# A change to a kernel

A Trainium2 kernel in Tile. Each change is traced through the code before it is run; then its result is given, and at the end why.

## The inputs

From the reference program:

~~~python
D_MODEL = 1024
BATCH = 1
SEQ = 2048
DEPTH = 1
DEC_BATCH = 1
DEC_SEQ = 2048
PAST_LEN = 128
HEAD_DIM = 64
N_HEADS = 8
N_KV_HEADS = 2
Q_PER_KV = N_HEADS // N_KV_HEADS
ATTN_WIDTH = N_HEADS * HEAD_DIM
KV_WIDTH = N_KV_HEADS * HEAD_DIM
N_FGROUPS = 8
FGROUP_DIM = 64
F_WIDTH = N_FGROUPS * FGROUP_DIM
MIX_WIDTH = ATTN_WIDTH + F_WIDTH
IN_WIDTH = ATTN_WIDTH + 2 * KV_WIDTH + ATTN_WIDTH + F_WIDTH + F_WIDTH
PLE_DIM = 256
GRID_W = 64
Q_BLOCK = 128
ROPE_THETA = 10000.0
EPS = 1e-6
kernel_name = "hybrid_gqa_fnet_encoder"
_drawn_inputs = setup_inputs
def setup_inputs(seed: int = 0) -> dict:
    key = jax.random.key(seed)
    ks = jax.random.split(key, 16)
    f32 = jnp.float32
    nrm = lambda k, shape, s: jax.random.normal(k, shape, f32) * s
    return {
        "x_prompt": nrm(ks[0], (BATCH, SEQ, D_MODEL), 1.0),
        "x_sample": nrm(ks[1], (DEC_BATCH, DEC_SEQ, D_MODEL), 1.0),
        "p_prompt": nrm(ks[2], (DEPTH, BATCH, SEQ, PLE_DIM), 1.0),
        "p_sample": nrm(ks[3], (DEPTH, DEC_BATCH, DEC_SEQ, PLE_DIM), 1.0),
        "g_norm": 1.0 + nrm(ks[4], (DEPTH, D_MODEL), 0.02),
        "w_in": nrm(ks[5], (DEPTH, D_MODEL, IN_WIDTH), D_MODEL ** -0.5),
        "g_q": 1.0 + nrm(ks[6], (DEPTH, HEAD_DIM), 0.02),
        "g_k": 1.0 + nrm(ks[7], (DEPTH, HEAD_DIM), 0.02),
        "w_fmix": nrm(ks[8], (DEPTH, N_FGROUPS, FGROUP_DIM, FGROUP_DIM), FGROUP_DIM ** -0.5),
        "w_out": nrm(ks[9], (DEPTH, MIX_WIDTH, D_MODEL), MIX_WIDTH ** -0.5),
        "g_ple": 1.0 + nrm(ks[10], (DEPTH, D_MODEL), 0.02),
        "w_ple_gate": nrm(ks[11], (DEPTH, D_MODEL, D_MODEL), D_MODEL ** -0.5),
        "w_ple": nrm(ks[12], (DEPTH, PLE_DIM, D_MODEL), PLE_DIM ** -0.5),
        "g_final": 1.0 + nrm(ks[13], (D_MODEL,), 0.02),
    }
def setup_inputs(seed=0):
    import zlib
    import numpy as np
    out = dict(_drawn_inputs(seed))
    spreads = {}
    factors = {'g_norm': 7.738,
     'g_q': 8.0,
     'g_k': 8.0,
     'g_ple': 64.0,
     'g_final': 7.503,
     'p_prompt': 2.987,
     'p_sample': 2.979,
     'w_ple_gate': 4.461,
     'w_ple': 2.982}
    for name, (base, spread) in spreads.items():
        noise = np.random.default_rng([zlib.crc32(name.encode()), seed]).standard_normal(out[name].shape)
        drawn = base * np.exp(spread * noise) if base else spread * noise
        out[name] = __import__('jax').numpy.asarray(drawn.astype(out[name].dtype))
    for name, factor in factors.items():
        out[name] = (out[name] * factor).astype(out[name].dtype)
    return out
~~~

## The kernel

This version passes the check below. Parts that the changes do not touch are left out, as marked.

~~~python
import math
from contextlib import ExitStack
import numpy as np
import concourse.bass as bass
import concourse.tile as tile
import concourse.bass_isa as bass_isa
from concourse import mybir
F32 = mybir.dt.float32
F16 = mybir.dt.float16
I32 = mybir.dt.int32
AF = mybir.ActivationFunctionType
ALU = mybir.AluOpType
AX = mybir.AxisListType
PSUM = bass.MemoryType.PSUM
SEQ = 2048
DM = 1024
NT = 16
# ... lines 18 to 20 left out
W_EXP = 14
QK_EXP = 9
V_SC = 2.0 ** -18
K_ONE = 2.0 ** 12
CAP = 5.0
# ... lines 26 to 32 stand in the diff
FP = 2
RATE = 1.15
FIRST, SLOW = 30, 0.85
# ... lines 36 to 40 left out
_E = mybir.EngineType
ALL = {_E.PE, _E.Activation, _E.DVE, _E.Pool, _E.SP}
# ... lines 43 to 56 left out
def shape_constants():
    f = np.float32
    order = token_order()
    inv = (f(10000.0) ** (-np.arange(16, dtype=f) / f(16))).astype(f)
# ... lines 61 to 81 left out
        mm = 128 - m if conj else m
        i, slot = (0, 1) if mm == 64 else (groups[g].index(mm), 0)
# ... lines 84 to 105 left out
    sc = 1.0 / math.sqrt(2048 * 64)
    m12 = np.stack([np.cos(a), np.sin(a)], 1) * sc
    m12 = np.concatenate([m12, m12], -1)
    ident = np.eye(128)
    return dict(
        c_rope=np.ascontiguousarray(rope),
# ... lines 112 to 114 left out
        c_m12=np.ascontiguousarray(m12.astype(f)),
        c_ident=ident.astype(f),
    )
class Build:
    def __init__(self, ctx, tc, a, y):
# ... lines 120 to 122 left out
        ep = ctx.enter_context
        self.const = ep(tc.tile_pool(name="const", bufs=1))
        self.st = ep(tc.tile_pool(name="st", bufs=2))
        self.psF = ep(tc.tile_pool(name="psF", bufs=3, space=PSUM))
# ... lines 127 to 133 stand in the diff
        self.kTd = [d(f"kTd{s}", (2, 128, NT, 2, 128), F16) for s in range(2)]
        self.vd = [d(f"vd{s}", (2, 128, NT, 64), F32) for s in range(2)]
        self.gd = [d(f"gd{s}", (128, NT, 512), F32) for s in range(2)]
# ... lines 137 to 143 stand in the diff
        self.nx += 1
        if self.psX is not None and self.nx % 8 < 5:
            return self.psX.tile([128, 512], F32, name="ps_x")
        return self.psF.tile([128, 512], F32, name="ps_f")
    def defer(self, fn, first=False):
        if self.dq is None:
# ... lines 150 to 155 left out
        (self.d1 if first else self.dq).append(go)
# ... lines 157 to 168 left out
        for _ in range(min(n, len(self.slow))):
# ... lines 170 to 180 left out
    def after(self, ticket, more=0):
        while self.dq is not None and (ticket[0] is None or self.nflush <= ticket[0] + more):
            yield None
    def keep(self, name, shape, dt=F32):
        return self.const.tile(shape, dt, name=name, tag=name)
    def rsqrt(self, x, n, u="", e=None, st=None):
        st = st or self.st
        e = e or self.nc.vector
        tl = lambda m: st.tile([128, n], F32, name=f"rs{u}{n}_{m}", tag=f"rs{u}{n}_{m}", bufs=2)
# ... lines 190 to 208 left out
    def pow2(self, name, m, exp):
        nc, st = self.nc, self.st
        mm = st.tile([128, 1], F32, name="p2_mm")
        nc.gpsimd.partition_all_reduce(mm[:], m, 128, bass_isa.ReduceOp.max)
        return self.pow2_all(name, mm, exp)
    def pow2_all(self, name, mm, exp):
# ... lines 215 to 219 left out
        s = self.keep(name + "_s", [128, 1])
        i = self.keep(name + "_i", [128, 1])
# ... lines 222 to 225 left out
    def scaled(self, name, ap, f):
        t = self.keep(name, [128, 1])
        self.nc.vector.tensor_scalar(out=t[:], in0=ap, scalar1=f, scalar2=None, op0=ALU.mult)
        return t
    def mul1(self, name, a, b):
# ... lines 231 to 252 stand in the diff
                m2 = st.tile([128, 8], F32, name="w_m2")
                nc.vector.tensor_tensor(out=m2[:], in0=mx[:], in1=g[:], op=ALU.mult)
                mx = m2
            m1 = st.tile([128, 1], F32, name="w_m1")
            nc.vector.tensor_reduce(out=m1[:], in_=mx[:], op=ALU.max, axis=AX.X, apply_absolute_value=True)
            mm = st.tile([128, 1], F32, name="p2_mm")
            nc.gpsimd.partition_all_reduce(mm[:], m1[:], 128, bass_isa.ReduceOp.max)
            yield 0.0
            s, i = self.pow2_all("w_" + name, mm, W_EXP)
            self.sc[name] = i
            if g is not None:
                gs = st.tile([128, 8], F32, name="w_gs")
                nc.vector.tensor_scalar(out=gs[:], in0=g[:], scalar1=s[:], scalar2=None, op0=ALU.mult)
# ... lines 266 to 279 stand in the diff
        def load(j):
            if j < 2 * nk:
                sl[j] = pool.tile([128, 512], F32, name="w_st", tag="w2k", bufs=self.nw2k)
                nc.sync.dma_start(sl[j][:, :cols], src[j % nk * 128:(j % nk + 1) * 128, :])
        for j in range(ahead):
            load(j)
            yield
        mx = st.tile([128, 8], F32, name="w_mx")
        for k in range(nk):
            load(k + ahead)
            self.defer(lambda w=sl.pop(k), k=k: nc.vector.tensor_reduce(
                out=mx[:, k:k + 1], in_=w[:, :cols], op=ALU.max, axis=AX.X, apply_absolute_value=True))
            yield
        f = [None] * nk
        def scale():
# ... lines 295 to 322 left out
        src = [self.a[n].rearrange("a o (t r) d -> r (a o t) d", t=NT) for n in ("p_prompt", "p_sample")]
        self.ptd = nc.dram_tensor("ptd", (2 * NT, 128, 4, 128), F16, kind="Internal").ap()
        self.pb = self.keep("pb", [128, 2 * NT])
        tl = {}
        def load(i):
            if i < NT:
                tl[i] = pool.tile([128, 2, 256], F32, name="p_in", tag="w2k", bufs=self.nw2k)
                j = 2 * i % NT
                nc.sync.dma_start(tl[i][:], src[2 * i // NT][:, j:j + 2, :])
# ... lines 332 to 357 left out
    def mm(self, ps, lhs, rhs, n=512, ks=8):
        i = 0
        for k in range(ks):
            for ia, ib in SPLIT3:
                self.nc.tensor.matmul(ps, lhs(ia, k), rhs(ib, k), start=(i == 0), stop=(i == 3 * ks - 1))
                i += 1
            if k + 1 < ks:
                yield 3 * n / 2400
        yield 3 * n / 2400
    def load_dft1x(self, pool, dma):
        self.dft1x = pool.tile([128, 2, 128], F32, name="dft1x", bufs=1)
        for i in range(2):
            dma(self.dft1x[:, i], self.a["c_dft1"][i])
    def setup(self, tmp):
        nc, a = self.nc, self.a
        self.gn = self.keep("gn", [128, 8])
        self.gp = self.keep("gp", [128, 8])
        nc.gpsimd.dma_start(self.gn[:], a["g_norm"].rearrange("o (k p) -> p (o k)", p=128))
        nc.gpsimd.dma_start(self.gp[:], a["g_ple"].rearrange("o (k p) -> p (o k)", p=128))
        self.gb = {}
# ... lines 378 to 389 stand in the diff
        nc.gpsimd.dma_start(self.ident[:], a["c_ident"])
    def setup2(self, tmp):
        nc, a, st = self.nc, self.a, self.st
        self.gqk = []
        for n in ("g_q", "g_k"):
            gb = self.gb[n]
            m = st.tile([128, 1], F32, name="g_m")
            nc.vector.tensor_reduce(out=m[:], in_=gb[:], op=ALU.max, axis=AX.X, apply_absolute_value=True)
            s, i = self.pow2_all(n, m, QK_EXP)
            self.sc[n] = i
            ns = self.scaled(n + "_n", s[:], -1.0)
            t = tmp.tile([128, 128], F32, name=n + "_t")
            nc.vector.tensor_scalar(out=t[:, :64], in0=gb[:], scalar1=s[:], scalar2=None, op0=ALU.mult)
            for d in range(4):
                src = d ^ 1
# ... lines 405 to 421 stand in the diff
            self.inv(n)
        for n in ("q", "kv"):
            t = self.mul1("sq_" + n, self.sc["inv_" + n][:], self.sc["inv_" + n][:])
            self.sc["ms_" + n] = self.scaled("ms_" + n, t[:], 1.0 / HD)
        t = self.mul1("qk_i", self.sc["g_q"][:], self.sc["g_k"][:])
        self.sc["s_scale"] = self.scaled("s_scale", t[:], HD ** -0.5)
# ... lines 428 to 438 stand in the diff
    def scales3(self):
        for n in ("pg0", "pg1"):
            self.sc["h_" + n] = self.scaled("h_" + n, self.sc[n][:], 0.5 / U_SC)
        for n in ("wp0", "wp1"):
            h = self.scaled("h_" + n, self.sc[n][:], 0.5 * 2.0 ** -W_EXP)
            self.sc["p_" + n] = self.keep("p_" + n, [128, 2 * NT])
            self.nc.vector.tensor_scalar(out=self.sc["p_" + n][:], in0=self.pb[:], scalar1=h[:], scalar2=None,
                                         op0=ALU.mult)
# ... lines 447 to 467 stand in the diff
                nc.sync.dma_start(x[:], self.xrow(s, c * CH + tt))
                X.setdefault(i, []).append(x)
        def sq_u(i):
            SU[i] = st.tile([128, CH], F32, name="n_su", bufs=3)
            for tt in range(CH):
                j = P.tile([128, 2 * DM], F16, name="jk", tag="sq", bufs=1)
                nc.scalar.activation(j[:, :DM], X[i][tt][:], AF.Square, accum_out=SU[i][:, tt:tt + 1])
        def square_z(i):
            sq = P.tile([128, CH, 10, 64], F32, name="sq", tag="sq", bufs=1)
            nc.scalar.activation(sq[:], Z[i][0][:], AF.Square)
            return sq
        def newton(iq, iu, sq):
            ms = P.tile([128, 11 * CH], F32, name="n_ms", bufs=2)
            q, u = ms[:, :10 * CH].rearrange("p (t h) -> p t h", t=CH), ms[:, 10 * CH:]
            if sq is not None:
                ss = P.tile([128, CH, 10], F32, name="q_ss", bufs=2)
                nc.vector.tensor_reduce(out=ss[:], in_=sq[:], op=ALU.add, axis=AX.X)
                for m, sl, _, _ in heads:
                    nc.vector.tensor_scalar(out=q[:, :, sl], in0=ss[:, :, sl], scalar1=self.sc["ms_" + m][:],
                                            scalar2=EPS, op0=ALU.mult, op1=ALU.add)
            else:
                nc.vector.memset(ms[:, :10 * CH], 1.0)
            if iu is not None:
                nc.vector.tensor_scalar(out=u, in0=SU.pop(iu)[:], scalar1=1.0 / DM / U_SC ** 2,
                                        scalar2=EPS / U_SC ** 2, op0=ALU.mult, op1=ALU.add)
            else:
                nc.vector.memset(u, 1.0)
            r = self.rsqrt(ms[:], 11 * CH, "q", st=P)
            if iu is not None:
                R[iu] = r[:, 10 * CH:]
            if sq is not None:
                rq = r[:, :10 * CH].rearrange("p (t h) -> p t h", t=CH)
                rs = P.tile([128, CH, 10], F32, name="q_rs", bufs=2)
                for m, sl, _, _ in heads:
                    nc.vector.tensor_scalar(out=rs[:, :, sl], in0=rq[:, :, sl], scalar1=self.sc["inv_" + m][:],
                                            scalar2=None, op0=ALU.mult)
                return rs
        def hi_u(i):
            HL[i] = []
            for tt in range(CH):
                hl = PU.tile([128, 2, DM], F16, name="hl", bufs=2)
                nc.scalar.activation(hl[:, 0, :], X[i][tt][:], AF.Copy, scale=R[i][:, tt:tt + 1])
                HL[i].append(hl)
        def lo_u(i, tt):
            s, c = steps[i]
            if tt == 0:
                U[i] = P.tile([128, CH, 2, 8, 128], F16, name="uc", bufs=3)
            uc = U[i]
            hl = HL[i][tt]
            nc.vector.scalar_tensor_tensor(out=hl[:, 1, :], in0=X[i][tt][:], scalar=R[i][:, tt:tt + 1],
                                           in1=hl[:, 0, :], op0=ALU.mult, op1=ALU.subtract)
            self.transpose_hl(hl, uc[:, tt])
            if tt == 1:
                del X[i], HL[i], R[i]
        def mm_q(i, tt):
# ... lines 523 to 528 stand in the diff
            if tt == 0:
# ... lines 530 to 540 stand in the diff
            def late():
                nc.vector.tensor_reduce(out=self.vmax[s][:, t:t + 1], in_=pkv[:, 128:256], op=ALU.max, axis=AX.X,
                                        apply_absolute_value=True)
                stores_next.append(lambda: nc.sync.dma_start(
# ... lines 545 to 550 stand in the diff
            T1[i] = t1 = P.tile([128, CH, 10, 64], F32, name="t1", bufs=2)
            rt = RT[i]
            for _, sl, nh, g in heads:
                nc.gpsimd.tensor_tensor(out=t1[:, :, sl, :], in0=qn[:, :, sl, :],
                                        in1=rt[:, g, :, 0:64].unsqueeze(2).to_broadcast([128, CH, nh, 64]),
                                        op=ALU.mult)
            del Z[i]
        def rope_q(i):
            qn, t1, rt = QN.pop(i), T1[i], RT.pop(i)
            t2 = P.tile([128, CH, 10, 64], F32, name="t2", bufs=1)
            r5 = lambda ap: ap.rearrange("p h (a b c) -> p h a b c", a=2, b=2)
            for _, sl, nh, g in heads:
# ... lines 563 to 570 left out
        def hi_q(i):
            t1 = T1[i]
# ... lines 573 to 580 left out
        def lo_q(i):
            s, c = steps[i]
            t1 = T1.pop(i)
            qs, ks = QS.pop(i)
            nc.vector.tensor_tensor(out=qs[:, :, :, 1, :], in0=t1[:, :, 0:8, :], in1=qs[:, :, :, 0, :], op=ALU.subtract)
            for tt in range(CH):
# ... lines 587 to 597 left out
                stores_next.append(st_)
        def sweep_part(us):
            while us > 0 and sweeps:
                try:
                    us -= next(sweeps[0])
                    if done:
                        done.append(True)
                        if len(done) % NBF == 0:
# ... lines 606 to 617 stand in the diff
            if ok(i - 1):
                load_rope(i - 1)
            stores, stores_next = stores_next, []
            for f in stores:
                f()
            del stores[:]
            if ok(i + 3):
                sq_u(i + 3)
            sq = square_z(i - 1) if ok(i - 1) else None
            if ok(i - 1):
                VL.pop((i - 1, 1))()
# ... lines 629 to 632 left out
            rs = None
            if ok(i - 1) or ok(i + 2):
                rs = newton(i - 1 if ok(i - 1) else None, i + 2 if ok(i + 2) else None, sq)
# ... lines 636 to 642 stand in the diff
                hi_u(i + 2)
                for tt in range(CH):
                    lo_u(i + 2, tt)
            if ok(i + 4):
                load_x(i + 4, 1)
            if ok(i - 2):
# ... lines 649 to 658 stand in the diff
                self.drain(bg)
                for f in stores_next:
                    f()
# ... lines 662 to 697 stand in the diff
    def sweep_f(self, s, c, uc, pool, W):
# ... lines 699 to 723 stand in the diff
        w2k = lambda n, k=512: pool.tile([128, 512], F32, name=n, tag="w2k", bufs=self.nw2k)
        n = CH * 128
        for r in range(4):
            ps = self.bank()
            yield from self.mm(ps[:, :n], lambda b, k: W["ga"][:, b, k, r * 128:(r + 1) * 128],
                               lambda b, k: uc[:, :, b, k, :], n)
            gt = w2k("gat")
            def more(r=r, gt=gt):
                nc.vector.tensor_reduce(out=self.tmax[s][:, c * 4 + r:c * 4 + r + 1], in_=gt[:, :n], op=ALU.max,
                                        axis=AX.X, apply_absolute_value=True)
                nc.gpsimd.dma_start(self.agd[s][1, r * 128:(r + 1) * 128, c * n:(c + 1) * n], gt[:, :n])
            self.silu2(gt[:, :n], ps[:, :n], self.sc["h_ga"], w2k("th"), more)
# ... lines 736 to 742 left out
    def fourier2(self, s, pool, hook=lambda: None):
        nc = self.nc
        w2k = lambda n: pool.tile([128, 512], F32, name=n, tag="w2k", bufs=self.nw2k)
# ... lines 746 to 772 left out
        def mix(t, fT, fx):
# ... lines 774 to 786 left out
            def both():
                for y in range(2):
                    nc.vector.tensor_tensor(out=fo[y][:], in0=ps[:], in1=fo[1][:],
                                            op=ALU.subtract if y else ALU.add)
                    nc.gpsimd.tensor_tensor(out=fo[y][:], in0=fo[y][:], in1=GF.pop((t, y))[:], op=ALU.mult)
            def fin():
                for y in range(2):
                    nc.vector.tensor_reduce(out=self.fmax[s][:, 2 * t + y:2 * t + y + 1], in_=fo[y][:], op=ALU.max,
                                            axis=AX.X, apply_absolute_value=True)
# ... lines 796 to 801 left out
        nc.sync.dma_start(cx[:], self.a["c_dft2x"])
        for t in range(FP):
# ... lines 804 to 810 stand in the diff
            g, c = [G.pop((t, i)) for i in range(2)], C.pop(t)
            fT = pool.tile([128, 4, 2, 128], F32, name="fT", bufs=2)
            fx = None
            for i in range(2):
                ps = self.bank()
# ... lines 816 to 818 left out
                nc.scalar.activation(fT[:, :, :, 64 * i:64 * i + 64], ps[:].rearrange("p (r y d) -> p r y d", r=4, y=2),
                                     AF.Copy, scale=self.sc["h_gf"][:])
# ... lines 821 to 823 left out
                u = next(prev, None)
                if u is not None:
                    yield u
            if t == 0:
                fx = pool.tile([128, 4, 128], F32, name="fx", bufs=1)
                ps = self.bank()
# ... lines 830 to 832 left out
                nc.scalar.activation(fx[:], ps[:].rearrange("p (r d) -> p r d", r=4), AF.Copy,
                                     scale=self.sc["h_gf"][:])
                yield 0.86
# ... lines 836 to 850 stand in the diff
            a, b = [[(s, kv, t) for t in range(NT)] for kv in range(2)]
            head, tail = (a[:LAG], []) if s else ([], b[NT - LAG:])
            a, b = a[len(head):], b[:NT - len(tail)]
            mix = sorted([((i + 0.5) / len(a), 0, x) for i, x in enumerate(a)] +
                         [((i + 0.5) / len(b) + 1e-3, 1, x) for i, x in enumerate(b)])
            units += head + [x for _, _, x in mix] + tail
        return units
    def attention(self, kvp):
# ... lines 859 to 862 left out
        kt, vt, Q, P, O, MX, ACC, AT, M4 = {}, {}, {}, {}, {}, {}, {}, {}, {}
# ... lines 864 to 872 left out
        def load_q(u):
            s, kv, t = units[u]
            q1, q2 = [(pool if u > 1 else kvp).tile([128, 4, 128], F16, name=f"q{b}" if u > 1 else f"q{b}_0",
                                                    bufs=3 if u > 1 else 2) for b in (1, 2)]
            src = self.qTd[s][t][:, 4 * kv:4 * kv + 4, :]
# ... lines 878 to 880 left out
        def scores(u, j):
            s, kv, t = units[u]
            q1, q2 = Q[u]
            P[u, j] = p = pool.tile([128, 2, 512], F32, name="p32", bufs=P32)
# ... lines 885 to 944 left out
            at = pool.tile([128, 2, 128], F32, name="at", bufs=2)
# ... lines 946 to 1013 left out
        mm = st.tile([128, 4], F32, name="mx4r")
# ... lines 1015 to 1022 left out
        sc, inv = self.pow2_all(f"mix{s}", b, W_EXP)
# ... lines 1024 to 1026 left out
        sc = []
        yield from self.after(self.defer(lambda: sc.append(self.mix_max(s))), 1)
        yield from self.after(self.defer(lambda: out.append(self.mix_scale(s, sc[0]))))
    def outp(self, pool0, ow, open_pool):
# ... lines 1031 to 1033 left out
        X, M, PT, HT, IN, TK, TM = ({} for _ in range(7))
        ok = lambda t: 0 <= t < N2
        def load(t):
            ag = pool0.tile([128, 3, 4, 128], F32, name="ag", bufs=1)
            IN[t] = ag
            d = self.agd[t // NT].rearrange("a (k p) c -> a p k c", p=128)[:, :, :, t % NT * 128:(t % NT + 1) * 128]
            return [
                lambda: nc.sync.dma_start(ag[:, 0], d[0]),
                lambda: nc.sync.dma_start(ag[:, 2], d[1]),
                lambda: nc.sync.dma_start(ag[:, 1].rearrange("p k q -> p (k q)"), self.fod[t // NT][t % NT]),
                *[lambda: None] * PAD,
                lambda: TM.update({t: self.defer(lambda: nc.gpsimd.tensor_tensor(
                    out=ag[:, 0], in0=ag[:, 0], in1=ag[:, 2], op=ALU.mult))}),
            ]
        def load_x(t):
            X[t] = pool.tile([128, DM], F32, name="h", bufs=4)
            nc.sync.dma_start(X[t][:], self.xrow(t // NT, t % NT))
# ... lines 1051 to 1095 left out
                sq = pool.tile([128, DM], F16, name="sq", bufs=1)[:]
# ... lines 1097 to 1143 left out
        first = load(0)
# ... lines 1145 to 1155 left out
        for t in range(N2 + 2):
# ... lines 1157 to 1172 left out
            if ok(t - 1):
                yield from along(out3(t - 1, 0), pr)
            if ok(t):
                yield from self.after(TK[t])
# ... lines 1177 to 1181 left out
                    t4 = out4(t - 2, r)
                yield us
            if ok(t - 1):
# ... lines 1185 to 1190 stand in the diff
                yield from self.after(t3)
                load_x(t + 1)
                yield from pr
                yield from self.after(tm.pop())
    def drain(self, g):
        for _ in g:
            pass
    def interleave(self, att, fill, total, steps):
        budget, done, n, live = 0.0, 0.0, float(steps), True
        self.dq = []
        for share in att:
            if n > 0:
                budget += max(total - done - budget, 0.0) / n * share
# ... lines 1204 to 1219 left out
    def run(self):
        nc, tc, a = self.nc, self.tc, self.a
        w_in = a["w_in"][0]
        cols = dict(q=(0, 512), kv=(512, 768), ga=(768, 1280), f=(1280, 1792), gf=(1792, 2304))
        pool = lambda n, b=1, **k: tc.tile_pool(name=n, bufs=b, reuse_waits="tile", **k)
        w_stack = ExitStack()
        with pool("psA", 5, space=PSUM) as self.psX, pool("A", side="right") as A:
            with pool("A1", side="right") as A1:
                u_stack = ExitStack()
                AU = u_stack.enter_context(pool("AU", side="right"))
                def early():
                    u_stack.close()
# ... lines 1232 to 1268 stand in the diff
                        yield from self.weight_far(f"wo{n}", a["w_out"][0][:, c], 512, None, A1)
# ... lines 1270 to 1284 stand in the diff
        self.psO = att_stack.enter_context(pool("psO", 1, space=PSUM))
        fill_stack = ExitStack()
        def att():
            yield self.atts.send(AP)
            yield from self.atts
        def fill():
            self.nw2k = NW
            C0 = fill_stack.enter_context(pool("C0", side="right"))
            with pool("B", side="right") as B:
                self.bd = B.tile([128, 2, 4, 128], F32, name="bd")
                nc.sync.dma_start(self.bd[:], self.bdd)
# ... lines 1296 to 1298 left out
                        w = pool.tile([128, 2, 8, 512], F16, name="w_" + n, tag="w16")
# ... lines 1300 to 1302 left out
                wl = [lambda n=n, k=k, p=p: wload(n, k, p)
                      for n, p in (("wo0", WP), ("wo1", WP), ("pg0", WP1), ("pg1", WP)) for k in range(4)]
                self.WF.clear()
                def hook(n=1):
                    for _ in range(n):
                        if wl:
                            wl.pop(0)()
                yield from self.fourier2(0, B, hook)
                out, go = self.outp(C0, ow, lambda: fill_stack.enter_context(pool("C", side="right"))), None
                for us in self.fourier2(1, B, hook):
                    go = go or next(out)
                    yield us
                hook(16)
            while not go:
# ... lines 1317 to 1323 stand in the diff
        att_stack.close()
        with pool("psD", 5, space=PSUM) as self.psX:
            self.drain(f)
        fill_stack.close()
        w_stack.close()
    def out_consts(self, pool):
# ... lines 1330 to 1332 left out
        return (wp, gfin), [lambda n=n: nc.sync.dma_start(wp[n][:], self.wd[f"wp{n}"]) for n in range(2)] + [
            lambda: nc.sync.dma_start(gfin[:], a["g_final"].rearrange("(o d) -> o d", o=1).to_broadcast([128, DM]))]
_INS = ["x_prompt", "x_sample", "p_prompt", "p_sample", "g_norm", "w_in", "g_q", "g_k", "w_fmix", "w_out",
# ... lines 1336 to 1340 left out
def arrange(inputs):
    order = token_order().reshape(-1)
    src = {n: np.ascontiguousarray(inputs[n]) for n in _INS}
    for n in ("x_prompt", "x_sample", "p_prompt", "p_sample"):
        src[n] = np.ascontiguousarray(src[n][..., order, :])
# ... lines 1346 to 1351 left out
def kernel(**inputs):
# ... lines 1353 to 1356 left out
    src = arrange(inputs)
# ... lines 1358 to 1365 left out
~~~

## The check

Each version is built for the chip and then run in the instruction-level simulator with its race detector on. The run must end, and the outputs must be finite and agree with the reference within bounds. A version can fail by a data race, a semaphore race, a deadlock, NaN or inf, wrong values, a read of memory that it has not written, or a refusal by the build. The simulator fills memory that was never written with NaN and refuses most reads of bytes that still belong to an earlier tile. Tile gives a tile its slot at its first write; tiles of one tag take their slots in the order in which the code first writes them, while other ready work may be reordered; a deadlock over slots is found when the kernel is built. The race detector takes semaphore waits and drains, with what follows from them, as order. Queue order serves between TensorE's matmuls and transposes, except in the row-tile case below; on another engine it does not order a compute instruction's write after an earlier compute instruction's read, whatever the distance. It also counts as data races, when nothing orders them, two engines on one PSUM bank and 32-partition quadrant, reads included; two matmuls from different row tiles of one tiling mode into one bank and quadrant; and two Pool instructions in which different Q7 cores both read or both write the same 16 partitions, the cores being counted from each operand's start partition. A wait on an engine's compute instruction covers its earlier compute instructions. Most reads of SBUF or PSUM bytes last written under another tensor's name are refused, padding included.

## Change 1, to the kernel above

~~~diff
--- before.py
+++ after.py
@@ -26,7 +26,6 @@
 FILL = 755.0
 AHEAD = 13
 PVG = 4
-NBG = 20
 NBF = 5
 NW = 14
 AH = 2
@@ -127,7 +126,7 @@
         self.psX, self.nx = None, 0
         self.dq, self.d1, self.nflush, self.bg = None, [], 0, iter(())
         self.slow, self.passed, self.step = [], set(), 0
-        self.nw2k = 9
+        self.nw2k = 10
         self.sc = {}
         d = lambda n, s, t: nc.dram_tensor(n, s, t, kind="Internal").ap()
         self.qTd = [d(f"qTd{s}", (NT, 128, 8, 128), F16) for s in range(2)]
@@ -137,7 +136,6 @@
         self.gfd = [d(f"gfd{s}", (NT, 128, 512), F32) for s in range(2)]
         self.fod = [d(f"fod{s}", (NT, 128, 512), F32) for s in range(2)]
         self.agd = [d(f"agd{s}", (2, 512, SEQ), F32) for s in range(2)]
-        self.roped = d("roped", (128, 2, NT, 128), F32)
         self.bdd = d("bdd", (128, 2, 4, 128), F32)
         self.wd = {}
     def bank(self):
@@ -231,22 +229,21 @@
         t = self.keep(name, [128, 1])
         self.nc.vector.tensor_tensor(out=t[:], in0=a, in1=b, op=ALU.mult)
         return t
-    def weights(self, blocks, pool, tag, bufs):
+    def weights(self, blocks, stage, ahead):
         nc, st = self.nc, self.st
         sl = {}
-        def load(b, k):
-            if b < len(blocks):
-                _, src, cols, _, _ = blocks[b]
-                w = pool.tile([128, 512], F32, name="w_st", tag=tag, bufs=bufs)
-                nc.sync.dma_start(w[:, :cols], src[k * 128:(k + 1) * 128, :])
-                sl[b, k] = w
-        for k in range(8):
-            load(0, k)
-        yield 0.0
+        def load(i):
+            if i < 8 * len(blocks):
+                _, src, cols, _, _ = blocks[i // 8]
+                sl[i] = stage(i % 8, cols)
+                nc.sync.dma_start(sl[i], src[i % 8 * 128:(i % 8 + 1) * 128, :])
+        for i in range(ahead):
+            load(i)
+            yield "loaded" if i == 7 else 0.0
         for b, (name, src, cols, g, dest) in enumerate(blocks):
             mx = st.tile([128, 8], F32, name="w_mx")
             for k in range(8):
-                nc.vector.tensor_reduce(out=mx[:, k:k + 1], in_=sl[b, k][:, :cols], op=ALU.max, axis=AX.X,
+                nc.vector.tensor_reduce(out=mx[:, k:k + 1], in_=sl[8 * b + k], op=ALU.max, axis=AX.X,
                                         apply_absolute_value=True)
                 yield 0.0
             if g is not None:
@@ -266,14 +263,14 @@
             dest = dest()
             yield 0.0
             for k in range(8):
-                w = sl.pop((b, k))
+                w = sl.pop(8 * b + k)
                 f = gs[:, k:k + 1] if g is not None else s[:]
-                nc.scalar.activation(dest[:, 0, k, :], w[:, :cols], AF.Copy, scale=f)
-                nc.vector.scalar_tensor_tensor(out=dest[:, 1, k, :], in0=w[:, :cols], scalar=f, in1=dest[:, 0, k, :],
+                nc.scalar.activation(dest[:, 0, k, :], w, AF.Copy, scale=f)
+                nc.vector.scalar_tensor_tensor(out=dest[:, 1, k, :], in0=w, scalar=f, in1=dest[:, 0, k, :],
                                                op0=ALU.mult, op1=ALU.subtract)
                 del w
-                load(b + 1, k)
-                yield 0.0
+                load(8 * b + k + ahead)
+                yield "split" if k == 7 else 0.0
     def weight_far(self, name, src, cols, g, pool):
         nc, st = self.nc, self.st
         sl, ahead, nk = {}, AH, src.shape[0] // 128
@@ -378,12 +375,6 @@
         for n in ("g_q", "g_k"):
             self.gb[n] = tmp.tile([128, 64], F32, name="b_" + n)
             nc.gpsimd.dma_start(self.gb[n][:], a[n].to_broadcast([128, 64]))
-        self.m12 = tmp.tile([64, 2, 128], F32, name="m12")
-        nc.gpsimd.dma_start(self.m12[:], a["c_m12"])
-        self.wfm = tmp.tile([64, 8, 64], F32, name="wfm")
-        nc.gpsimd.dma_start(self.wfm[:], a["w_fmix"].rearrange("o g c d -> c (o g) d"))
-        self.bd0 = tmp.tile([128, 2, 4, 128], F32, name="bd0")
-        nc.gpsimd.memset(self.bd0[:], 0.0)
         self.dft1 = self.keep("dft1", [128, 128])
         nc.gpsimd.dma_start(self.dft1[:], a["c_dft1"][2])
         self.ident = self.keep("ident", [128, 128])
@@ -405,17 +396,27 @@
                 nc.vector.tensor_scalar(out=t[:, 64 + 16 * d:80 + 16 * d], in0=gb[:, 16 * src:16 * src + 16],
                                         scalar1=(ns if d % 2 == 0 else s)[:], scalar2=None, op0=ALU.mult)
             self.gqk.append(t)
-        m12, wf, bd = self.m12, self.wfm, self.bd0
+        self.tmax = [self.keep(f"tmax{s}", [128, 32]) for s in range(2)]
+        self.vmax = [self.keep(f"vmax{s}", [128, 16]) for s in range(2)]
+        self.fmax = [self.keep(f"fmax{s}", [128, 16]) for s in range(2)]
+    def channel_map(self, pool):
+        nc, a = self.nc, self.a
+        tl = lambda n, *s: pool.tile(list(s), F32, name=n, tag="w2k", bufs=self.nw2k)
+        m12, wf, bd = tl("m12", 64, 2, 128), tl("wfm", 64, 8, 64), [tl("bd", 128, 4, 128) for _ in range(2)]
+        nc.sync.dma_start(m12[:], a["c_m12"])
+        nc.sync.dma_start(wf[:], a["w_fmix"].rearrange("o g c d -> c (o g) d"))
+        for v in range(2):
+            nc.gpsimd.memset(bd[v][:], 0.0)
+        for _ in range(4):
+            yield
         for v in range(2):
             ps = self.bank()
             nc.tensor.matmul(ps[:], m12[:, v, :], wf[:].rearrange("c g d -> c (g d)"), start=True, stop=True)
             pv = ps[:].rearrange("p (r e d) -> p r e d", e=2, d=64)
-            nc.vector.tensor_copy(bd[0:64, v, :, 0:64], pv[0:64, :, 0, :])
-            nc.vector.tensor_copy(bd[64:128, v, :, 64:128], pv[64:128, :, 1, :])
-        nc.sync.dma_start(self.bdd, bd[:])
-        self.tmax = [self.keep(f"tmax{s}", [128, 32]) for s in range(2)]
-        self.vmax = [self.keep(f"vmax{s}", [128, 16]) for s in range(2)]
-        self.fmax = [self.keep(f"fmax{s}", [128, 16]) for s in range(2)]
+            nc.vector.tensor_copy(bd[v][0:64, :, 0:64], pv[0:64, :, 0, :])
+            nc.vector.tensor_copy(bd[v][64:128, :, 64:128], pv[64:128, :, 1, :])
+            yield
+            nc.sync.dma_start(self.bdd[:, v], bd[v][:])
     def scales(self):
         st = self.st
         for n in ("q", "kv"):
@@ -428,11 +429,14 @@
         self.sc["s_nscale"] = self.scaled("s_nscale", t[:], -(HD ** -0.5))
     def inv(self, n):
         self.sc["inv_" + n] = self.scaled("inv_" + n, self.sc[n][:], 1.0 / U_SC)
-    def scales2(self):
-        for n in ("ga", "f", "gf"):
-            self.inv(n)
-        for n in ("ga", "gf"):
-            self.sc["h_" + n] = self.scaled("h_" + n, self.sc["inv_" + n][:], 0.5)
+    def scale_f(self):
+        self.inv("f")
+    def scale_gf(self):
+        self.inv("gf")
+        self.sc["h_gf"] = self.scaled("h_gf", self.sc["inv_gf"][:], 0.5)
+    def scale_ga(self):
+        self.inv("ga")
+        self.sc["h_ga"] = self.scaled("h_ga", self.sc["inv_ga"][:], 0.5)
         t = self.mul1("va_i", self.sc["inv_kv"][:], self.sc["h_ga"][:])
         self.sc["a_bound"] = t
         self.sc["a_scale"] = self.scaled("a_scale", t[:], 1.0 / V_SC)
@@ -447,21 +451,25 @@
     def xrow(self, s, t):
         v = self.a["x_prompt" if s == 0 else "x_sample"]
         return v.rearrange("o (t r) d -> t (o r) d", t=NT)[t]
-    def project(self, P, PU, W, early):
+    def project(self, P, PU, W, early, wkv, wq, wga, bg, mid):
         nc, st = self.nc, self.st
         CH, NC = 2, NT // 2
         order = [0] * NC + [1] * NC
         steps = [(s, order[:i].count(s)) for i, s in enumerate(order)]
         n = len(steps)
         v3 = lambda ap: ap.rearrange("p (h d) -> p h d", d=64)
-        X, SU, R, HL, U, Z, QN, T1, QS, VL, RT, PQ = ({} for _ in range(12))
+        X, SU, R, HL, U, Z, QN, T1, QS, VL, RT, PQ, PK = ({} for _ in range(13))
         stores, stores_next = [], []
         ok = lambda j: j is not None and 0 <= j < n
         heads = (("q", slice(0, 8), 8, 0), ("kv", slice(8, 10), 2, 1))
         def load_rope(i):
             c = steps[i][1]
             RT[i] = P.tile([128, 2, CH, 128], F32, name="rt", bufs=2)
-            nc.sync.dma_start(RT[i][:], self.roped[:, :, c * CH:(c + 1) * CH, :])
+            nc.sync.dma_start(RT[i][:, 1], self.a["c_rope"][c * CH:(c + 1) * CH].rearrange("t p d -> p t d"))
+        def rope_tables(i):
+            for g in range(2):
+                nc.gpsimd.tensor_tensor(out=RT[i][:, g], in0=RT[i][:, 1], op=ALU.mult,
+                                        in1=self.gqk[g][:].unsqueeze(1).to_broadcast([128, CH, 128]))
         def load_x(i, tt):
                 s, c = steps[i]
                 x = PU.tile([128, DM], F32, name="x", bufs=5)
@@ -523,6 +531,11 @@
             PQ[i, tt] = self.bank()
             uc = U[i]
             self.drain(self.mm(PQ[i, tt][:], lambda b, k: uc[:, tt, b, k, :], lambda b, k: W["q"][:, b, k, :]))
+        def mm_kv(i, tt):
+            PK[i, tt] = self.bank()
+            uc = U[i]
+            self.drain(self.mm(PK[i, tt][:, :256], lambda b, k: uc[:, tt, b, k, :], lambda b, k: W["kv"][:, b, k, :],
+                               256))
         def mm_tile(i, tt):
             s, c = steps[i]
             t = c * CH + tt
@@ -530,11 +543,10 @@
                 Z[i] = (P.tile([128, CH, 10, 64], F32, name="z", bufs=2),
                         P.tile([128, CH, 2, 64], F32, name="vs", bufs=2))
             z, vs = Z[i]
-            uc = U[i]
             if (i, tt) not in PQ:
                 mm_q(i, tt)
-            pq, pkv = PQ.pop((i, tt)), self.bank()
-            self.drain(self.mm(pkv[:, :256], lambda b, k: uc[:, tt, b, k, :], lambda b, k: W["kv"][:, b, k, :], 256))
+                mm_kv(i, tt)
+            pq, pkv = PQ.pop((i, tt)), PK.pop((i, tt))
             nc.scalar.activation(z[:, tt, 0:8, :], v3(pq[:]), AF.Copy)
             nc.scalar.activation(z[:, tt, 8:10, :], v3(pkv[:, 0:128]), AF.Copy)
             nc.scalar.activation(vs[:, tt], v3(pkv[:, 128:256]), AF.Copy, scale=V_SC)
@@ -545,6 +557,7 @@
                     self.vd[s][:, :, t, :].rearrange("v p d -> p v d"), vs[:, tt]))
             VL[i, tt] = late
         def norm_q(i, rs):
+            rope_tables(i)
             QN[i] = qn = P.tile([128, CH, 10, 64], F32, name="qn", bufs=1)
             nc.gpsimd.tensor_tensor(out=qn[:], in0=Z[i][0][:], in1=rs[:].unsqueeze(3).to_broadcast([128, CH, 10, 64]),
                                     op=ALU.mult)
@@ -606,12 +619,21 @@
                             next(bg, None)
                 except StopIteration:
                     del sweeps[0]
-        def weights_part():
-            for _ in range(NBG):
-                if not done:
-                    done.extend([True] * (next(bg) is True))
         sweeps, done = [], []
-        def iteration(i, bg):
+        def append(i):
+            sweeps.append(self.sweep_chunk(*steps[i], U.pop(i), P, self.WF))
+        def make_u(i, iq=None):
+            sq = square_z(iq) if iq is not None else None
+            rs = newton(iq, i, sq)
+            hi_u(i)
+            for tt in range(CH):
+                lo_u(i, tt)
+            if iq is not None:
+                norm_q(iq, rs)
+        def until(g, word):
+            while next(g) != word:
+                pass
+        def iteration(i):
             nonlocal stores, stores_next
             if ok(i + 4):
                 load_x(i + 4, 0)
@@ -636,7 +658,6 @@
             if ok(i):
                 mm_tile(i, 0)
             sweep_part(1000.0 if i < n else (10.0, 8.0, 7.0, 100.0)[i - n])
-            weights_part()
             if ok(i - 1):
                 norm_q(i - 1, rs)
             if ok(i + 2):
@@ -649,10 +670,9 @@
                 hi_q(i - 2)
             if ok(i):
                 VL.pop((i, 0))()
-            weights_part()
             if ok(i):
                 mm_tile(i, 1)
-                sweeps.append(self.sweep_chunk(*steps[i], U.pop(i), P, self.WF))
+                append(i)
             if i == n - 3:
                 early()
             if i == n + 3:
@@ -662,36 +682,66 @@
                 del stores_next[:]
         for tt in range(CH):
             load_x(0, tt)
-        yield
+        until(wkv, "loaded")
+        for _ in range(2):
+            next(wq)
         sq_u(0)
+        newton(None, 0, None)
+        hi_u(0)
+        for _ in range(3):
+            next(wkv)
+        for tt in range(CH):
+            lo_u(0, tt)
+        until(wq, "loaded")
+        until(wkv, "split")
+        until(bg, "loaded")
         for tt in range(CH):
             load_x(1, tt)
-        yield
-        newton(None, 0, None)
-        hi_u(0)
         for tt in range(CH):
-            yield
-            lo_u(0, tt)
+            mm_kv(0, tt)
+        until(wq, "split")
+        for tt in range(CH):
+            mm_q(0, tt)
+        mid()
+        for tt in range(CH):
+            mm_tile(0, tt)
+        VL.pop((0, 0))()
+        append(0)
+        until(bg, "split")
+        until(wga, "loaded")
+        sweep_part(10.0)
+        sq_u(1)
+        make_u(1)
         load_x(2, 0)
         load_x(2, 1)
         load_x(3, 0)
-        yield
+        load_rope(0)
+        until(bg, "split")
+        for f in stores_next:
+            f()
+        del stores_next[:]
         for tt in range(CH):
-            mm_q(0, tt)
-        sq_u(1)
-        newton(None, 1, None)
-        hi_u(1)
-        lo_u(1, 0)
-        yield
+            mm_tile(1, tt)
+        VL.pop((0, 1))()
+        sweep_part(11.9)
+        VL.pop((1, 0))()
+        sq_u(2)
         load_x(3, 1)
-        lo_u(1, 1)
-        sq_u(2)
-        yield
-        bg = yield
-        for i in range(n + 4):
-            while i == 1 and not done:
-                done.extend([True] * (next(bg) is True))
-            iteration(i, bg)
+        until(bg, "split")
+        next(bg)
+        done.append(True)
+        sweep_part(1000.0)
+        append(1)
+        make_u(2, 0)
+        load_x(4, 0)
+        load_x(4, 1)
+        sq_u(3)
+        make_u(3)
+        load_x(5, 0)
+        load_x(5, 1)
+        sq_u(4)
+        for i in range(2, n + 4):
+            iteration(i)
     def sweep_chunk(self, s, c, uc, pool, W):
         yield from self.sweep_f(s, c, uc, pool, W)
         yield from self.sweep_ga(s, c, uc, pool, W)
@@ -699,25 +749,28 @@
         nc = self.nc
         CH = 2
         w2k = lambda n, k=512: pool.tile([128, 512], F32, name=n, tag="w2k", bufs=self.nw2k)
+        F = {}
+        def first(tt):
+            t = c * CH + tt
+            pf = self.bank()
+            nc.tensor.matmul(pf[:], self.dft1[:] if t % 8 else self.dft1x[:, t // 8], F.pop(tt)[:], start=True, stop=True)
+            ge = w2k("ge")
+            nc.scalar.activation(ge[:], pf[:], AF.Copy)
+            nc.gpsimd.dma_start(self.gd[s][:, t, :], ge[:])
+            return 0.86
+        for tt in range(CH):
+            ps = self.bank()
+            yield from self.mm(ps[:], lambda b, k: uc[:, tt, b, k, :], lambda b, k: W["f"][:, b, k, :])
+            F[tt] = w2k("ft")
+            nc.scalar.activation(F[tt][:], ps[:], AF.Copy, scale=self.sc["inv_f"][:])
         for tt in range(CH):
             t = c * CH + tt
-            lhs = lambda b, k: uc[:, tt, b, k, :]
-            dft1 = self.dft1[:] if t % 8 else self.dft1x[:, t // 8]
             ps = self.bank()
-            yield from self.mm(ps[:], lhs, lambda b, k: W["f"][:, b, k, :])
-            ft = w2k("ft")
-            nc.scalar.activation(ft[:], ps[:], AF.Copy, scale=self.sc["inv_f"][:])
-            ps = self.bank()
-            yield from self.mm(ps[:], lhs, lambda b, k: W["gf"][:, b, k, :])
+            yield from self.mm(ps[:], lambda b, k: uc[:, tt, b, k, :], lambda b, k: W["gf"][:, b, k, :])
             gt = w2k("gt")
             self.silu2(gt[:], ps[:], self.sc["h_gf"], w2k("th"),
                        lambda t=t, gt=gt: nc.gpsimd.dma_start(self.gfd[s][t], gt[:]))
-            pf = self.bank()
-            nc.tensor.matmul(pf[:], dft1, ft[:], start=True, stop=True)
-            yield 0.86
-            ge = w2k("ge")
-            nc.scalar.activation(ge[:], pf[:], AF.Copy)
-            nc.gpsimd.dma_start(self.gd[s][:, t, :], ge[:])
+            yield first(tt)
     def sweep_ga(self, s, c, uc, pool, W):
         nc = self.nc
         CH = 2
@@ -804,7 +857,8 @@
             loads(t)
         while todo:
             todo.pop(0)()
-            yield 0.0
+        for _ in range(3):
+            yield None
         prev = iter(())
         for t in range(8):
             loads(t + FP)
@@ -836,15 +890,6 @@
             prev = mix(t, fT, fx)
         yield from prev
         yield from self.after(self.tick, 1)
-    def rope_tables(self, pool):
-        nc = self.nc
-        tab = pool.tile([128, NT, 128], F32, name="rope1")
-        nc.gpsimd.dma_start(tab[:], self.a["c_rope"].rearrange("t p d -> p t d"))
-        for i in range(2):
-            g = tab if i else pool.tile([128, NT, 128], F32, name="rope0")
-            nc.gpsimd.tensor_tensor(out=g[:], in0=tab[:], in1=self.gqk[i][:].unsqueeze(1).to_broadcast([128, NT, 128]),
-                                    op=ALU.mult)
-            nc.gpsimd.dma_start(self.roped[:, i], g[:])
     def unit_order(self):
         units = []
         for s in range(2):
@@ -1185,6 +1230,9 @@
                 PT.pop(t - 1)
                 HT.pop(t - 1)
                 tf = TK[t - 1]
+            if t == 0:
+                for _ in range(4):
+                    yield None
             if ok(t):
                 tk = out2(t, q)
             if ok(t + 1):
@@ -1232,37 +1280,46 @@
                     KV = w_stack.enter_context(pool("kv"))
                     self.atts = self.attention(KV)
                     next(self.atts)
-                    self.WP1 = w_stack.enter_context(pool("wts1"))
                 W, self.WF = {}, {}
                 block = lambda n, d: (n, w_in[:, cols[n][0]:cols[n][1]], cols[n][1] - cols[n][0], self.gn, d)
                 for n in ("q", "kv"):
                     W[n] = A.tile([128, 2, 8, cols[n][1] - cols[n][0]], F16, name="wr_" + n)
                 manual = tc.manual_schedule(engines=ALL)
                 manual.__enter__()
-                with pool("A0") as A0:
-                    self.setup(A0)
-                    self.load_dft1x(A1, nc.gpsimd.dma_start)
-                    pj = self.project(A1, AU, W, early)
-                    wq = self.weights([block(n, lambda n=n: W[n]) for n in ("q", "kv")], A0, "w_st", 14)
-                    for p, w in ((1, 1), (1, 2), (1, 3), (1, 4), (1, 9), (1, 9), (1, 9)):
-                        for _ in range(p):
-                            next(pj)
-                        for _ in range(w):
-                            next(wq)
-                    self.drain(wq)
-                    self.setup2(A0)
-                    self.rope_tables(A0)
-                    self.scales()
-                next(pj)
+                self.setup(A1)
+                self.load_dft1x(A1, nc.gpsimd.dma_start)
                 WP = w_stack.enter_context(pool("wts", 3))
+                held = {}
+                def places(tags, m):
+                    def stage(k, cols):
+                        if k % m == 0:
+                            tag, n = tags[k // m]
+                            held[tag, k // m] = A1.tile([128, m, cols], F32, name="w_" + tag, tag=tag, bufs=n)
+                        t = held[tags[k // m][0], k // m]
+                        if k % m == m - 1:
+                            del held[tags[k // m][0], k // m]
+                        return t[:, k % m, :]
+                    return stage
+                def stage(k, cols):
+                    return A1.tile([128, 512], F32, name="w_st", tag="w2k", bufs=self.nw2k)[:, :cols]
                 def wtile(n):
                     def go():
                         self.WF[n] = WP.tile([128, 2, 8, 512], F16, name="w_" + n, tag="w16")
                         return self.WF[n]
                     return go
+                wkv = self.weights([block("kv", lambda: W["kv"])], places([("qn", 1), ("t2", 1)], 4), 8)
+                wq = self.weights([block("q", lambda: W["q"])], places([("z", 2), ("z", 2), ("t1", 2), ("t1", 2)], 2), 8)
+                def mid():
+                    self.setup2(A1)
+                    self.scales()
+                wga = self.weights([block("ga", wtile("ga"))], places([("t1", 2), ("t1", 2), ("qn", 1), ("t2", 1)], 2), 8)
                 def rest():
-                    yield from self.weights([block(n, wtile(n)) for n in ("f", "gf", "ga")], A1, "w2k", self.nw2k)
-                    self.scales2()
+                    names = iter((self.scale_f, self.scale_gf, self.scale_ga))
+                    for g in (self.weights([block(n, wtile(n)) for n in ("f", "gf")], stage, 8), wga):
+                        for x in g:
+                            if x == "split":
+                                next(names)()
+                            yield x
                     yield True
                     for n in range(2):
                         c = slice(n * 512, (n + 1) * 512)
@@ -1270,15 +1327,13 @@
                         yield from self.weight_far(f"pg{n}", a["w_ple_gate"][0][:, c], 512, self.gp, A1)
                         yield from self.weight_far(f"wp{n}", a["w_ple"][0][:, c], 512, None, A1)
                     yield from self.embed_rows(A1)
+                    yield from self.channel_map(A1)
                     self.scales3()
-                try:
-                    pj.send(rest())
-                except StopIteration:
-                    pass
+                self.project(A1, AU, W, early, wkv, wq, wga, rest(), mid)
                 manual.__exit__(None, None, None)
         self.psX = None
         att_stack = ExitStack()
-        WP1 = self.WP1
+        WP1 = w_stack.enter_context(pool("wts1"))
         AP = att_stack.enter_context(pool("att"))
         self.psS = att_stack.enter_context(pool("psS", 2, space=PSUM))
         self.psM = att_stack.enter_context(pool("psM", 1, space=PSUM))
@@ -1317,7 +1372,7 @@
                 yield None
                 go = next(out)
             yield from out
-        with tc.manual_schedule(engines={_E.PE, _E.Activation, _E.DVE}):
+        with tc.manual_schedule(engines={_E.PE, _E.Activation, _E.DVE, _E.SP}):
             f = fill()
             self.interleave(att(), f, FILL, 8 * 64 * (PVG - 1) // PVG * (1 + RATE) / 2 + AHEAD + 7 * RATE)
         self.step = 10 ** 9
~~~

### Trace

1. The hunks in order.
 - `NBG` goes; `nw2k` 9→10; the DRAM tensor `roped` goes.
 - `weights` takes `stage` and `ahead` and yields "loaded" and "split".
 - `setup` loses m12, wfm and bd0; `channel_map` rebuilds them in tag w2k and writes `bdd[:, v]`.
 - `scales2` is split into `scale_f`, `scale_gf` and `scale_ga`.
 - `load_rope` reads `c_rope`; a new `rope_tables(i)` works in `RT[i]`.
 - `mm_kv` and `PK` are added; `project` becomes a plain function with a hand-written start.
 - `sweep_f` does both f products, then gf.
 - `fourier2` and `outp` change their yields.
 - `run` drops A0, stages weights in tags qn, t2, z and t1, and opens `wts1` later.
 - SP joins the second manual schedule.

2. Staging shapes. kv uses `[("qn",1),("t2",1)], 4`: tiles [128,4,256] F32, 4096 B, against 5120 B for [128,2,10,64]. q uses m=2, cols 512, again 4096 B, in z, z, t1, t1. ga uses t1, t1, qn, t2. The bufs agree with the later tiles (z 2, t1 2, qn 1, t2 1). `held` is keyed by (tag, k//m), so two t1 tiles do not collide, and every key is deleted at its last k. All fit.

3. Can a staging load wait on a reader issued later? wkv takes qn and t2 first. wq takes both z and both t1, each fresh. wga's eight loads follow `until(wkv,"split")` and `until(wq,"split")`, so the readers of its four places are already issued. Z[0] and Z[1] come after wq's split. T1[0] and QN[0] are first written in `make_u(2, 0)`, after the third `until(bg,"split")`, which is ga's. No backward wait.

4. Generator words by hand. `rest` runs f, gf, then wga, which already stands at "loaded". The first "split" calls `scale_f`, the second `scale_gf`, the third `scale_ga`; each call precedes its yield. `next(bg)` then yields True. `scale_ga` reads `inv_kv`, set through `mid()`'s `scales()`. For kv alone, `load(8*b+k+8)` has i=8..15, which is not below 8, so nothing loads. `w_mx` has two slots; wq's is created only after wkv's split, so they do not pile up.

5. Does a sweep use an unfinished weight or scale? Each mm yield is 3·512/2400 = 0.64. `sweep_part(10.0)`: 15 yields make 9.6, the 16th 10.24; the stop is at the last f yield of tt=1, with only F[0] written. `inv_f` exists. w2k then holds eight gf pieces plus ft, 9 of 10. `sweep_part(11.9)`: F[1], eight gf yields 5.12, first(0) 0.86, eight more 5.12, total 11.10; 0.8 is left, so one more step, first(1), gives 11.96 and it stops. No ga matmul runs yet. `sweep_part(1000.0)` follows the ga split. Closed.

6. w2k later: `channel_map` holds m12, wfm and two bd, 4 slots. The sweep can hold F[1], old gt, ge, new gt, th or F[0], F[1], gt, th: 5 or 4. The total 9 fits 10.

7. `channel_map` contents: m12 is [64,2,128], wfm [64,8,64], each filled by its DMA. bd is memset whole, then two 64-partition blocks are copied by VectorE, which may read PSUM. The matmul writes 512 fp32, one bank. Both halves of `bdd` are stored before `fill` loads it, because `self.drain(bg)` at i = n+3 ends the generator.

8. PSUM banks held across the start. At `mid()`: PK(0,0), PK(0,1), PQ(0,0), PQ(0,1), four consecutive `bank()` calls, at most three of which fall in psF. Later pkv(0,1), the sweep's second f bank, pkv(1,0), pq(1,1) and pkv(1,1) are live together. Does psF (three) fill up? `transpose_hl` is left out; with T banks a call, the indices are 2T+2, 2T+6, 4T+8, 4T+9, 4T+10. For T=4 that is 10, 14, 24, 25, 26: only 14 falls in psF. For T=2: 6, 10, 16, 17, 18: one. For T=1: 4, 8, 12, 13, 14: two. Slots come from a free pool, so a long-held bank only shrinks the pool. Deferred reads such as `VL[1,1]` keep one bank until iteration 2, with others still free.

9. Rope. `rope_tables` writes `RT[i][:, 0]` from `[:, 1]`, then multiplies `[:, 1]` in place. g=0 goes first, so the raw table is read before it is overwritten. All of it is SBUF on Pool, with operands from partition 0, so each core keeps its own partitions. The Trainium skill warns that Pool instructions need a semaphore wait where cores cross; none cross here, and Tile tracks the write after read. `gqk` now lives in A1, alive through the project phase, and is made in `mid()` before `norm_q(0)`. `load_rope(0)` precedes `make_u(2,0)`; `load_rope(1)` is in iteration 2.

10. Bookkeeping on entry to iteration 2. X: 4 and 5 loaded, then 6's first tile: five of five. SU: `sq_u(4)` done, `newton(1, 4)` pops it. U: 1 waits in the sweep, 2 and 3 are made; U4 comes after `sweep_part(1000.0)` has issued U1's sweep: three slots suffice. VL(0,0), (0,1), (1,0) are popped by hand, (1,1) by iteration 2. Stores of (0,1) and (1,0) run at iteration 2's start, before vs of Z[2] is written. norm_q(0) was done by hand, norm_q(1) is iteration 2's; hi_q(0) follows. No index is skipped. Lines 629–632 are left out.

11. `newton(None, 0, None)` memsets the q part and fills u, so rsqrt reads no unwritten column. The `sq` tag (one slot) is read by `newton` before the next `sq_u`.

12. Space. A1 gains 2048 B (w2k) plus two [128,64] and two [128,128] tiles, 1536 B, about 3.5 KiB; A0 is gone and `wts1` no longer overlaps A. A total cannot be formed from the printed lines.

13. SP under manual order: could a load block SP while its slot's reader needs a later SP load? The `fourier2` loads for t=0 and 1 are now issued at once, followed by three `yield None`, which `fill` passes on unchanged. `outp` puts `load_x(t + 1)` after `after(t3)`. The tiles' counts and several loads are left out; the printed order shows readers issued before their slots are reloaded, or waits through `after`. None gives a cycle; some risk stays here.

14. Forecast: the start-up is consistent in slots, scales and order. The riskiest new access is the ga staging into t1, qn and t2, closed by `until(wq, "split")` and `until(wkv, "split")` before it and by ga's own split before `make_u(2, 0)`. The remaining risk is a slot deadlock, from in-order SP or the held banks, and then space. A pass is expected.

Verdict before the run: it passes the check (chance of passing: 73 in 100).

### Result

The version passed the check. It also gave the right result on a Trainium2 chip.

## Why change 1 passed

A near version deadlocked:

~~~text
DeadlockException: Deadlock detected!
Tile ft_517 (needed by I-518, InstActivation from kernel.py::764) is waiting for a slot of tag 'w2k' of pool 'A1' (bufs=10); all of that tag's slots are held by w_st_429, w_st_431, w_st_460, w_st_464, w_st_468, w_st_472, w_st_476, w_st_480, w_st_484, w_st_488.
If the tiles on a line above must be live at the same time, raise bufs= for their tag or give some of them another tag.
  line 1414, in kernel: with tile.TileContext(nc) as tc:
~~~

From that version to this one:

~~~diff
--- before.py
+++ after.py
@@ -452,5 +452,5 @@
         v = self.a["x_prompt" if s == 0 else "x_sample"]
         return v.rearrange("o (t r) d -> t (o r) d", t=NT)[t]
-    def project(self, P, PU, W, early, wkv, wq, bg, mid):
+    def project(self, P, PU, W, early, wkv, wq, wga, bg, mid):
         nc, st = self.nc, self.st
         CH, NC = 2, NT // 2
@@ -709,4 +709,5 @@
         append(0)
         until(bg, "split")
+        until(wga, "loaded")
         sweep_part(10.0)
         sq_u(1)
@@ -1312,10 +1313,12 @@
                     self.setup2(A1)
                     self.scales()
+                wga = self.weights([block("ga", wtile("ga"))], places([("t1", 2), ("t1", 2), ("qn", 1), ("t2", 1)], 2), 8)
                 def rest():
                     names = iter((self.scale_f, self.scale_gf, self.scale_ga))
-                    for x in self.weights([block(n, wtile(n)) for n in ("f", "gf", "ga")], stage, self.nw2k):
-                        if x == "split":
-                            next(names)()
-                        yield x
+                    for g in (self.weights([block(n, wtile(n)) for n in ("f", "gf")], stage, 8), wga):
+                        for x in g:
+                            if x == "split":
+                                next(names)()
+                            yield x
                     yield True
                     for n in range(2):
@@ -1327,5 +1330,5 @@
                     yield from self.channel_map(A1)
                     self.scales3()
-                self.project(A1, AU, W, early, wkv, wq, rest(), mid)
+                self.project(A1, AU, W, early, wkv, wq, wga, rest(), mid)
                 manual.__exit__(None, None, None)
         self.psX = None
~~~

The tight place is tag `w2k`, ten slots, at `sweep_part(10.0)`. That call issues `F[tt] = w2k("ft")` for tt=0 between the f and gf weight splits. ACT and DVE are in manual order there, so the gf staging tiles have their readers behind that activation.

The near version staged f, gf and ga with `ahead` equal to `self.nw2k`, 10. `load(8 * b + k + ahead)` with b=0 loads pieces 10 to 17, so after f's split the tag holds pieces 8 to 17: eight of gf and two of ga. The message lists exactly ten `w_st` holders, two (429, 431) and then eight spaced by four, which fits two look-ahead loads plus one load per split. `ft_517` found no slot.

The passing version uses `stage, 8` for f and gf only: pieces 8 to 15 are held and `ft` is the ninth of ten. Pieces from 16 on fail `i < 8 * len(blocks)`, and ga goes to t1, qn and t2 through `places`.

The rule, that a tile waits for a slot whose readers are issued later on an ordered engine, comes from the message and the kernel's manual schedule.

The trace in hindsight. The forecast was right. Step 5 decided it: eight gf pieces plus `ft` make 9 of 10, which recounts correctly, as do 16 yields of 0.64 giving 10.24 and the second sweep's 11.96. Step 3 closes the ga staging that frees those slots. Step 14 puts the ga staging first as the riskiest access; the near run broke at the `w2k` count of step 5 instead. Step 8 guessed the banks per `transpose_hl`; step 12's total and step 13's SP loads rested on left-out lines. The pass settles all three for the build and simulator; the chip result is also right.

To carry over. When weight staging shares a tag with compute tiles under a manual schedule, count the look-ahead loads still unread at the point where the first compute tile of that tag is written. A look-ahead equal to the tag's bufs, all of it loaded and still unread at that point, leaves that tile no slot.
